# Modulated Fourier and recurrent mixing block, then a product-key expert layer

A Trainium2 kernel in Tile, and a series of changes to it. Each change is traced through the code, then its result is given.

The kernel loads input, gate and output weights through two-slot `raw` tags, splits each matrix into high and low halves, and multiplies them on the Tensor engine as three products per term; modulation weights come through `raw` or `b` tiles and are multiplied unsplit. The first phase keeps its working tiles in 35 slots of tag `b`: normalised inputs, the `hx` pairs, gates, decays, scans and Fourier tiles. `in_order` fixes the sync queue for the first loads and then the Tensor, Scalar and Vector engines to program order, while GpSimd runs beside them under generated semaphores. The second phase scores product keys, takes top candidates, and sums expert rows, partly through dense groups (`phase_a`, `phase_v`) and partly through gathered rows run as `jobs` between the group steps.

## The inputs

The reference program's inputs, by name, type and shape:

~~~text
x: float32 [1, 512, 1024]
c: float32 [1, 1024]
ctx: float32 [1, 256, 1024]
c_ctx: float32 [1024]
w_mod: float32 [1, 1024, 6144]
b_mod: float32 [1, 6144]
norm1_g: float32 [1, 1024]
w_in: float32 [1, 1024, 1536]
conv_w: float32 [1, 4, 512]
conv_b: float32 [1, 512]
lru_w_a: float32 [1, 2, 8, 64, 64]
lru_b_a: float32 [1, 2, 512]
lru_w_x: float32 [1, 2, 8, 64, 64]
lru_b_x: float32 [1, 2, 512]
lru_lambda: float32 [1, 2, 512]
fourier_out_g: float32 [1, 512]
lru_out_g: float32 [1, 512]
w_out: float32 [1, 1024, 1024]
norm2_g: float32 [1, 1024]
peer_w_q: float32 [1, 1024, 2048]
peer_sub_keys: float32 [1, 8, 2, 128, 128]
peer_u: float32 [1, 16384, 1024]
peer_v: float32 [1, 16384, 1024]
final_norm_g: float32 [1024]
~~~

## The kernel

This version passes the check below. Parts that the changes do not touch are left out, as marked.

~~~python
import itertools
from contextlib import ExitStack
import numpy as np
import concourse.bass as bass
import concourse.tile as tile
from concourse import mybir
F32 = mybir.dt.float32
F32R = mybir.dt.float32r
F16 = mybir.dt.float16
U32 = mybir.dt.uint32
I32 = mybir.dt.int32
AF = mybir.ActivationFunctionType
ALU = mybir.AluOpType
P = 128
T = 512
C = 256
L = C + T
ND = 8
NB = 4
EPS = 1e-6
GSC = 8192.0
ROWLEN = [16, 8, 5, 4, 3, 2, 2, 2] + [1] * 8
START = [sum(ROWLEN[:r]) for r in range(16)]
NCAND = 50
TC = 16
TG = 160
TB = TG - P
QB = P // TB
TD = T - TG
NCH = TD // TC
NSP = 5
JG = 8
NG = P // JG
V_BMOD, V_N1, V_N2, V_FN, V_CW, V_CB, V_BA, V_BX, V_LAM, V_FG, V_LG, V_SEL, V_SEL2 = (
    0, 48, 56, 64, 72, 88, 92, 100, 108, 116, 120, 124, 132)
NV = 136
NBUF = 35
NACT = 20
NW = 8
RA, RV, RS = 15, 13, 11
PASSING = (2, 5)
KEPT = (2, 5, 7)
def build(tc, xT, ctxT, c2t, vecs, wm, wu, wf, wg, wgate, wo, wq, keys, u, v, urow, vrow,
# ... lines 44 to 46 left out
    V, S, G, PE = nc.vector, nc.scalar, nc.gpsimd, nc.tensor
    es = ExitStack()
    cpool = es.enter_context(tc.tile_pool(name="const", bufs=1))
    xpool = es.enter_context(tc.tile_pool(name="xres", bufs=1))
    raws = es.enter_context(tc.tile_pool(name="raw", bufs=2))
    wspl = es.enter_context(tc.tile_pool(name="wsplit", bufs=2))
    psum = es.enter_context(tc.tile_pool(name="psum", bufs=1, space=bass.MemoryType.PSUM))
    dpool = es.enter_context(tc.tile_pool(name="dram", bufs=1, space=bass.MemoryType.DRAM))
    def act(o, i, f, bias=None, scale=None, **kw):
        if bias is not None:
            kw["bias"] = bias
        if scale is not None:
            kw["scale"] = scale
        return S.activation(o, i, f, **kw)
    def after(ins, prev, why):
        if prev is not None:
            tc.add_manual_dep(ins, prev.name,
                              mybir.DependencyInfo(mybir.DependencyClass.NoSync,
                                                   mybir.DependencyReason.DATA), reason=why)
    last = [None]
    def traced():
        return nc.cur_bb.bb.instructions
    def in_order(first, engines):
        ins = traced()
        k = next(n for n in reversed(range(len(ins))) if ins[n] is first)
        prev = {}
        for i in list(ins[k:]):
            if i.engine in engines:
                after(i, prev.get(i.engine), "program order")
                prev[i.engine] = i
        return ins[-1], prev
    def hold_back(mark, engines):
        at, prev = mark
        ins = traced()
        k = next(n for n in reversed(range(len(ins))) if ins[n] is at)
        for i in list(ins[k + 1:]):
            if i.engine in engines and i.engine in prev:
                after(i, prev[i.engine], "program order")
    def tact(*a, **kw):
        ins = act(*a, **kw).ins
        after(ins, last[0], "activation table order")
        last[0] = ins
    def pst(tag="ps", n=512, dt=F32):
        return psum.tile([P, n], dt, tag=tag, name="ps_" + tag, bufs={"ps": 5, "pm": 1, "pa": 2}[tag])
    def load(ap, st="", cuts=1):
        t = raws.tile([P, 2048], F32, tag="raw" + st, name="raw")
        n = 2048 // cuts
        for c in range(cuts):
            nc.sync.dma_start(t[:, c * n:(c + 1) * n], ap[:, c * n:(c + 1) * n])
        return t
    lo_ins = [None]
    lo_by = [G]
    def split(dst, src, lo_eng=None):
        act(dst[0], src, AF.Copy)
        lo_ins[0] = (lo_eng or V).tensor_tensor(dst[1], src, dst[0].bitcast(F32), op=ALU.subtract).ins
        return dst
    def split_w(raw, h, lo_eng=None, st=""):
        return split((wspl.tile([P, 1024], F32R, tag="whi" + st, name="whi"),
                      wspl.tile([P, 1024], F32R, tag="wlo" + st, name="wlo")),
                     raw[:, h * 1024:(h + 1) * 1024], lo_eng)
    def mm3(ps, a, b, start, stop):
        PE.matmul(ps, a[0], b[0], start=start, stop=False)
        PE.matmul(ps, a[0], b[1], start=False, stop=False)
        PE.matmul(ps, a[1], b[0], start=False, stop=stop)
    def cut(pair, sl):
        return pair[0][:, sl], pair[1][:, sl]
    vec = cpool.tile([P, NV], F32, name="vec")
    first_load = nc.sync.dma_start(vec, vecs).ins
    ones = cpool.tile([P, P], F32, name="ones")
    V.memset(ones, 1.0)
    epst = cpool.tile([P, 1], F32, name="epst")
    V.memset(epst, EPS)
    mods = cpool.tile([P, 48], F32, name="mods")
    modc = cpool.tile([P, 16], F32, name="modc")
    def rsqrt(r, m, ss, n):
        tact(r, ss, AF.Abs_reciprocal_sqrt, bias=epst, scale=1.0 / n)
        V.tensor_scalar(m, ss, 1.0 / n, EPS, op0=ALU.mult, op1=ALU.add)
        V.scalar_tensor_tensor(m, m, -0.5, r, op0=ALU.mult, op1=ALU.mult)
        V.tensor_tensor(m, m, r, op=ALU.mult)
        V.scalar_tensor_tensor(r, m, 1.5, r, op0=ALU.add, op1=ALU.mult)
    px = ExitStack()
    xspool = px.enter_context(tc.tile_pool(name="xsp", bufs=1, side="right"))
    x2 = [(xpool if d in KEPT else xspool).tile([P, T], F32, name=f"x{d}") for d in range(ND)]
    rstd2 = xspool.tile([P, T], F32, name="rstd2")
    p1 = ExitStack()
    bp = p1.enter_context(tc.tile_pool(name="b", bufs=NBUF))
    p1c = p1.enter_context(tc.tile_pool(name="p1c", bufs=1))
    def bt(dt=F32, n=L):
        return bp.tile([P, n], dt, tag="b", name="b")
    def bt2(n):
        return bt(F32R, n), bt(F32R, n)
    cc = cpool.tile([P, ND, 2], F32, name="cc")
    nc.sync.dma_start(cc, c2t)
    gel2 = p1c.tile([P, 1024], F32, name="gel2")
    cc32 = cpool.tile([P, ND, 32], F32, name="cc32")
    V.memset(cc32, 0.0)
    ahead = {n: [bt()[:, :512] for j in range(4)] for n in range(4, 8)}
    xn = [bt() for d in range(ND)]
    rawm = {}
    def mod_load(n, st=""):
        t = load(wm[n // 8, n % 8], st)
        rawm[n] = [t[:, j * 512:(j + 1) * 512] for j in range(4)]
    def mod_load_b(n):
        rawm[n] = ahead.get(n) or [bt()[:, :512] for j in range(4)]
        for j, t in enumerate(rawm[n]):
            nc.sync.dma_start(t, wm[n // 8, n % 8, :, j * 512:(j + 1) * 512])
    for d in range(ND):
        nc.sync.dma_start(x2[d], xT[d])
    for n in range(4):
        mod_load(n, ("", "U")[n % 2])
    for d in range(ND):
        nc.sync.dma_start(xn[d][:, :C], ctxT[d])
    rawu = {0: load(wu[0], cuts=2)}
    for n in range(4, 8):
        mod_load_b(n)
    rawu[1] = load(wu[1], "U")
    graw = load(wgate)
    in_order(first_load, (nc.sync.engine,))
    start = traced()[-1]
    lam = vec[:, V_LAM:V_LAM + 8]
    sp, e_, s_, q_, z8, n8 = (cpool.tile([P, 8], F32, name=n) for n in ("sp", "e_", "s_", "q_", "z8", "n8"))
    tact(e_, lam, AF.Abs)
    tact(e_, e_, AF.Exp, scale=-1.0)
    sg = cpool.tile([P, ND, 2], F32, name="sg")
    tact(sg, cc, AF.Sigmoid)
    V.tensor_tensor(cc32[:, :, 0:2], cc, sg, op=ALU.mult)
    modp = {}
    def mod_mm(n):
        t = rawm.pop(n)
        if n < 8 or n >= 16:
            m, first, final = -1 - n // 4, n % 4 == 0, n % 4 == 3
            ds = [2 * (n % 4) + j // 2 for j in range(4)]
        else:
            m, first, final = n // 8, n % 8 == 0, n % 8 == 7
            ds = [n % 8] * 4
        if first:
            modp[m] = pst("pm")
        for j in range(4):
            PE.matmul(modp[m][32 * j:32 * j + 32], cc32[:, ds[j]], t[j], start=first, stop=final)
    def half_turned(n):
        sb = bt(F32, 512)
        act(sb, modp[-1 - n // 4], AF.Copy)
        pT = pst("pa", 32)
        for b in range(4):
            PE.matmul(pT[:, 4 * b:4 * b + 4], sb[:, b * P:(b + 1) * P], vec[:, V_SEL2:V_SEL2 + 4], start=True, stop=True)
        return pT[:, :16].rearrange("p (b j z) -> p z j b", b=4, j=2)
    def half_biased(pv, o, outs):
        for k, mm in enumerate(outs):
            V.tensor_tensor(mm[:, o:o + 8].rearrange("p (j b) -> p j b", j=2), pv[:, k],
                            vec[:, V_BMOD + o:V_BMOD + o + 8].rearrange("p (j b) -> p j b", j=2), op=ALU.add)
    def mod_out(m):
        sb = bt(F32, 512)
        act(sb, modp[m], AF.Copy)
        pT = pst("pa", 32)
        for b in range(4):
            PE.matmul(pT[:, 8 * b:8 * b + 8], sb[:, b * P:(b + 1) * P], vec[:, V_SEL:V_SEL + 8], start=True, stop=True)
        pv = pT.rearrange("p (b j z) -> p z j b", b=4, j=4)
        sl = slice(16 * m, 16 * m + 16)
        V.tensor_tensor(mods[:, sl].rearrange("p (j b) -> p j b", j=4), pv[:, 0],
                        vec[:, V_BMOD + 16 * m:V_BMOD + 16 * m + 16].rearrange("p (j b) -> p j b", j=4), op=ALU.add)
    hx = []
    rstd = bt()
    m = bt()
    def mean_squares(src, n, ss, ds):
        for d in ds:
            sq = gel2[:, d % (1024 // n) * n:][:, :n]
            act(sq[:, :n], src[d], AF.Square)
            if n == T:
                if d % 2 == 0:
                    even = sq
                    continue
                V.tensor_tensor(sq[:, :n], sq[:, :n], even[:, :n], op=ALU.add)
            PE.matmul(ss[:, :n], ones, sq[:, :n], start=(d < 2 if n == T else d == 0), stop=(d == ND - 1))
    sx, sc = slice(C, L), slice(0, C)
    ssx, ssc = pst(), pst()[:, :C]
# ... lines 222 to 235 left out
    V.tensor_scalar(n8, sp, -8.0, None, op0=ALU.mult)
    for n in range(4):
        mod_mm(n)
    half_biased(half_turned(3), 8, (mods, modc))
    A1 = cpool.tile([P, 2, ND], F32, name="A1")
    for z, mm in enumerate((mods, modc)):
        V.scalar_tensor_tensor(A1[:, z], mm[:, 8:16], 1.0, vec[:, V_N1:V_N1 + 8], op0=ALU.add, op1=ALU.mult)
    def hx_norm(d, z, src, sl):
        V.scalar_tensor_tensor(xn[d][:, sl], src, A1[:, z, d:d + 1], rstd[:, sl], op0=ALU.mult, op1=ALU.mult)
# ... lines 245 to 248 left out
    for d in range(ND):
        hx_norm(d, 1, xn[d][:, sc], sc)
    mod_mm(4)
    mod_mm(5)
    wpu = [split_w(rawu[0], h) for h in range(2)]
    mod_mm(6)
    mod_mm(7)
    half_biased(half_turned(7), 0, (mods, modc))
    parts = ((sc, modc), (sx, mods))
    def hx_high(d):
        hx.append(bt2(L))
        for sl, mm in parts:
            act(hx[d][0][:, sl], xn[d][:, sl], AF.Identity, bias=mm[:, d:d + 1])
    def hx_low(d):
        for sl, mm in parts:
            V.scalar_tensor_tensor(hx[d][1][:, sl], xn[d][:, sl], mm[:, d:d + 1], hx[d][0][:, sl].bitcast(F32),
                                   op0=ALU.add, op1=ALU.subtract)
    pss0 = [(pst(), pst()) for h in range(2)]
    def u_mm(pss, wps, d):
        for h in range(2):
            a = cut(wps[h], slice(d * P, (d + 1) * P))
            mm3(pss[h][0][:, :C], a, cut(hx[d], slice(0, C)), d == 0, d == ND - 1)
            mm3(pss[h][1], a, cut(hx[d], slice(C, L)), d == 0, d == ND - 1)
# ... lines 272 to 275 left out
    wpu1 = [split_w(rawu[1], h, V, "U") for h in range(2)]
    opened = in_order(start, (PE.engine, S.engine, V.engine))
    pads = []
    for n in range(2):
        pad = p1c.tile([P, 259 + 8 * 67], F32, name=f"pad{n}")
        G.memset(pad, 0.0)
        pads.append(pad)
    def u_evac(k, psc, psx):
        pad = pads[k % 2]
        act(pad[:, 2:258], psc[:, :C], AF.Copy)
        act(pad[:, 259:].rearrange("p (r w) -> p r w", r=8)[:, :, 2:66],
            psx.rearrange("p (r w) -> p r w", r=8), AF.Copy)
# ... lines 288 to 306 left out
    def y_split(k):
        split(ys[k][1], ys[k][0])
# ... lines 309 to 312 left out
    def gates(k):
        w, h = k // 2, k % 2
        y, yp = ys[k]
        for dr in range(2):
            gt = []
            for g in range(2):
                o = ((dr * 2 + g) * 2 + h) * P
                a = cut(gp[w], slice(o, o + P))
                psc = pst()
                psx = pst()
                mm3(psc[:, :C], a, cut(yp, slice(0, C)), True, True)
                mm3(psx, a, cut(yp, slice(C, L)), True, True)
                r = bt()
                o = (V_BA if g == 0 else V_BX) + 4 * dr + k
                tact(r[:, :C], psc[:, :C], AF.Sigmoid, bias=vec[:, o:o + 1])
                tact(r[:, C:], psx, AF.Sigmoid, bias=vec[:, o:o + 1])
                gt.append(r)
            G.tensor_tensor(gt[1], gt[1], y, op=ALU.mult)
            rr[k, dr], xx[k, dr] = gt
    aa = {}
    def decays(ks):
        for k in ks:
            for dr in range(2):
                o = 4 * dr + k
                r = rr[k, dr]
                a = aa[k, dr] = bt()
                tact(a, r, AF.Exp, scale=n8[:, o:o + 1])
                tact(r, r, AF.Tanh, scale=z8[:, o:o + 1])
                a2 = bt()
                V.tensor_tensor(a2, a, a, op=ALU.mult)
                V.scalar_tensor_tensor(r, a2, 1.0, r, op0=ALU.add, op1=ALU.mult)
    def scans(ks):
        for k in ks:
            for dr in range(2):
                r, xi, a = rr[k, dr], xx[k, dr], aa[k, dr]
                tact(r, r, AF.Sqrt)
                V.tensor_tensor(xi, xi, r, op=ALU.mult)
                if dr == 0:
                    V.tensor_tensor_scan(r, a, xi, 0.0, op0=ALU.mult, op1=ALU.add)
                    hsum.append(r)
                else:
                    V.tensor_tensor_scan(r[:, C - 1::-1], a[:, C - 1::-1], xi[:, C - 1::-1], 0.0,
                                         op0=ALU.mult, op1=ALU.add)
                    V.tensor_tensor_scan(r[:, L - 1:C - 1:-1], a[:, L - 1:C - 1:-1], xi[:, L - 1:C - 1:-1],
                                         r[:, 0:1], op0=ALU.mult, op1=ALU.add)
                    V.tensor_tensor(hsum[-1][:, C:], hsum[-1][:, C:], r[:, C:], op=ALU.add)
    c64_sb = p1c.tile([P, 2, 2, P], F32R, name="c64_sb")
# ... lines 360 to 363 left out
    def gate_weights(k):
        w, h = k // 2, k % 2
        if h == 0:
            rawg[0] = load(wg[w], "U")
        wpg[k] = split_w(rawg[0], h, V, "U")
    def gate_branch(k):
        ps = pst("pa")
        for d in range(ND):
            mm3(ps, cut(wpg[k], slice(d * P, (d + 1) * P)), cut(hx[d], slice(C, L)), d == 0, d == ND - 1)
        t = gel2[:, k * 512:(k + 1) * 512] if k < 2 else bt(F32, 512)
        act(t, ps, AF.Copy)
        gel.append(t)
    def u_block(k):
        pss = (pst(), pst())
        for d in range(ND):
            a = cut(wpu1[k % 2], slice(d * P, (d + 1) * P))
            mm3(pss[0][:, :C], a, cut(hx[d], slice(0, C)), d == 0, d == ND - 1)
            mm3(pss[1], a, cut(hx[d], slice(C, L)), d == 0, d == ND - 1)
        u_evac(k, *pss)
    def mod_cols(w, st=""):
        mod_load(8 + w, st)
        if w:
            mod_mm(7 + w)
        if w == 8:
            mod_out(1)
# ... lines 389 to 406 left out
    mod_cols(1)
    gate_branch(0)
    gate_weights(2)
    y_split(3)
    gp[1] = split_w(graw, 1)
    decays([0, 1])
    gate_branch(1)
    gate_weights(3)
    scans([0, 1])
    mod_cols(2)
    gate_branch(2)
    gate_branch(3)
    gates(2)
    gates(3)
    mod_cols(3)
    fps = [pst() for _ in range(4)]
    rawf = [load(wf[w]) for w in range(2)]
    def f_weights(k):
        return split_w(rawf[k // 2], k % 2)
    def f_mm(k, wp):
        for e in range(2):
            d = 2 * k + e
            b = cut(wp, slice(e * 512, (e + 1) * 512))
            for t4 in range(4):
                mm3(fps[t4], cut(hx[d], slice(C + t4 * P, C + (t4 + 1) * P)), b, d == 0, d == ND - 1)
    f0 = f_weights(0)
    f1 = f_weights(1)
    mod_cols(4, "U")
    mod_cols(5, "U")
    decays([2])
    f_mm(0, f0)
    f0 = f_weights(2)
    decays([3])
    f_mm(1, f1)
    mod_cols(6, "U")
    f1 = f_weights(3)
    scans([2])
    f_mm(2, f0)
    f_mm(3, f1)
    raw = load(dft, "U")
    dsb = [split_w(raw, s, V, "U") for s in range(2)]
    rawo = [load(wo[w]) for w in range(2)]
    def out_weights(k):
        wp = split_w(rawo[k // 2], k % 2, V, ("", "U")[k // 2 % 2])
        if k % 2 and k < 4:
            rawo.append(load(wo[2 + k // 2]))
        return wp
    fs = [split(bt2(512), fps[t4]) for t4 in range(4)]
    scans([3])
    Ys = []
    def dft_seq(k):
        ps = pst()
        for s in range(2):
            for t4 in range(4):
                a = cut(fs[t4], slice(k * P, (k + 1) * P))
                mm3(ps[:, s * 256:(s + 1) * 256], a, cut(dsb[s], slice(t4 * 256, (t4 + 1) * 256)), t4 == 0, t4 == 3)
        return split(bt2(512), ps)
    def dft_head(k, ab):
# ... lines 465 to 470 left out
        Y = bt(F32, 512)
# ... lines 472 to 477 left out
    def scaled_split(src, col):
        hi, lo = bt2(512)
        act(hi, src, AF.Copy, scale=col)
        V.scalar_tensor_tensor(lo, src, col, hi.bitcast(F32), op0=ALU.mult, op1=ALU.subtract)
        return hi, lo
    def dft_out(k, Y):
        Ys.append(scaled_split(Y, vec[:, V_FG + k:V_FG + k + 1]))
    def dft_sum(k, Y):
        act(Y, Y, AF.Square)
        if k:
            G.tensor_tensor(Y0, Y0, Y, op=ALU.add)
# ... lines 489 to 523 left out
    mr = []
    def rec_norm(k):
        rx = hsum[k][:, C:]
        V.tensor_tensor(rx, rx, r, op=ALU.mult)
        mr.append(scaled_split(rx, vec[:, V_LG + k:V_LG + k + 1]))
    def out_mm(k, wp, ms):
        pss = []
        for e in range(2):
            ps = pst("ps")
            for c in range(NB):
                o = (e * 4 + c) * P
                mm3(ps, cut(wp, slice(o, o + P)), ms[c], c == 0, c == NB - 1)
            pss.append(ps)
        return pss
    def out_add(k, pss, r=None):
        for e in range(2):
            d = 2 * (k % 4) + e
            if r is None:
                V.scalar_tensor_tensor(x2[d], pss[e], mods[:, 16 + d:17 + d], x2[d], op0=ALU.mult, op1=ALU.add)
            else:
                t = bt(F32, 512)
                V.scalar_tensor_tensor(t, pss[e], mods[:, 16 + d:17 + d], r, op0=ALU.mult, op1=ALU.mult)
                G.tensor_tensor(x2[d], x2[d], t, op=ALU.add)
    sq2 = bt(F32, 512)
    ss2 = []
    def x2_sums(k):
        if k == 3:
            ss2.append(pst("pa"))
        for e in range(2):
            d = 2 * k + e
            sq = bt(F32, 512) if d else sq2
            act(sq, x2[d], AF.Square)
            if d == ND - 1:
                PE.matmul(ss2[0], ones, sq, start=False, stop=True)
            elif d == ND - 2:
                PE.matmul(ss2[0], ones, sq2, start=True, stop=False)
                PE.matmul(ss2[0], ones, sq, start=False, stop=False)
            elif d:
                G.tensor_tensor(sq2, sq2, sq, op=ALU.add)
    psk = {}
    for k in range(8):
        psk[k] = out_mm(k, wpo[k], Ys if k < 4 else mr)
        if k == 1:
            ssf, ssr = pst("pa"), pst("pa")
            PE.matmul(ssf, ones, Y0, start=True, stop=True)
            PE.matmul(ssr, ones, sqr, start=True, stop=True)
            rF = bt(F32, 512)
            rsqrt(rF, bt(F32, 512), ssf, 512)
            r = bt(F32, 512)
            rsqrt(r, bt(F32, 512), ssr, 512)
            out_add(0, psk[0], rF)
        if k:
# ... lines 576 to 580 left out
        if 0 < k < 3:
            rec_norm(2 * k - 2)
            rec_norm(2 * k - 1)
        if k < 3:
            mod_cols(9 + k, "U")
        if k == 3:
            mod_mm(19)
            half_biased(half_turned(19), 32, (mods,))
        if k in (3, 4):
            mod_load_b(14 + 2 * k)
            mod_load_b(15 + 2 * k)
        if k == 5:
            raw0 = load(wq[0])
        if k == 6:
            wpq = [split_w(raw0, p, V) for p in range(2)]
    x2_sums(3)
    rsqrt(rstd2, bt(F32, 512), ss2[0], 1024)
    for n in range(20, 24):
        mod_mm(n)
    last_gates = half_turned(23)
    in_order(start, (PE.engine, S.engine, V.engine))
    if "x2" in dbg:
        for d in range(ND):
            nc.sync.dma_start(dbg["x2"][d], x2[d])
    hold_back(opened, (S.engine, V.engine, PE.engine))
    p1.close()
    if "stop1" in dbg:
        for d in range(ND):
            nc.sync.dma_start(out[d], x2[d])
        es.close()
        return
    hp = es.enter_context(tc.tile_pool(name="h2", bufs=1))
    ap_ = es.enter_context(tc.tile_pool(name="acts", bufs=3))
    pt0 = ExitStack()
    tp = pt0.enter_context(tc.tile_pool(name="tmp", bufs=4))
    A2 = hp.tile([P, ND], F32, name="A2")
    V.tensor_scalar(A2, mods[:, 32:40], 1.0, None, op0=ALU.add)
    V.tensor_tensor(A2, A2, vec[:, V_N2:V_N2 + 8], op=ALU.mult)
    eyeR = hp.tile([P, P], F32R, name="eyeR")
    G.dma_start(eyeR, eye)
    def tmp():
        return tp.tile([P, T], F32, tag="sq", name="sq")
    h2 = []
    for d in range(ND):
        xn = tmp()
        hi, lo = hp.tile([P, T], F32R, name=f"h2h{d}"), hp.tile([P, T], F32R, name=f"h2l{d}")
        shift = mods[:, 24 + d:25 + d]
        V.scalar_tensor_tensor(xn, x2[d], A2[:, d:d + 1], rstd2, op0=ALU.mult, op1=ALU.mult)
        act(hi, xn, AF.Identity, bias=shift)
        V.scalar_tensor_tensor(lo, xn, shift, hi.bitcast(F32), op0=ALU.add, op1=ALU.subtract)
        h2.append((hi, lo))
    half_biased(last_gates, 40, (mods,))
    pt0.close()
    X2d = dpool.tile([ND, P, T], F32, name="X2d")
    for d in range(ND):
        if d not in KEPT:
            nc.sync.dma_start(X2d[d], x2[d])
    px.close()
    gx = tc.tile_pool(name="gx", bufs=1)
    gxp = es.enter_context(gx)
    eidx = gxp.tile([P, P], I32, name="eidx")
    gw = gxp.tile([P, P], F32, name="gw")
    dots = gxp.tile([P, P], F32, name="dots")
    eidxB = gxp.tile([P, P // QB], I32, name="eidxB")
    gwB = gxp.tile([P, P // QB], F32, name="gwB")
    dotsB = gxp.tile([P, P // QB], F32, name="dotsB")
    pt = ExitStack()
    tpool = pt.enter_context(tc.tile_pool(name="tok", bufs=1))
    pq = ExitStack()
    qp = pq.enter_context(tc.tile_pool(name="q", bufs=2))
    def transposed(n):
        return tpool.tile([P, T], F16, name=n)
    posT, i1T, i2T, ghT, glT = (transposed(n) for n in ("posT", "i1T", "i2T", "ghT", "glT"))
    M = qp.tile([P, 4, 2, 8, 16], F32, name="M", bufs=1)
    I = qp.tile([P, 4, 2, 8, 16], U32, name="I", bufs=1)
    SC = qp.tile([P, 4, 8, 16], F32, name="SC", bufs=1)
    PO = qp.tile([P, 4, 8, 16], U32, name="PO", bufs=1)
    def top16(src, n, vals, idx):
        V.max(vals[:, 0:8], src)
        V.max_index(idx[:, 0:8], vals[:, 0:8], src)
        rest = qp.tile([P, n], F32, tag=f"rest{n}", name="rest")
# ... lines 662 to 664 left out
    def scores(h, p, kp, qT):
        sc = qp.tile([P, T], F32, tag="sc", name="sc")
        for b in range(2):
            ps = pst().rearrange("p (t c) -> p t c", t=2)
            for t in range(2):
                a = cut(qT, slice((2 * b + t) * P, (2 * b + t + 1) * P))
                PE.matmul(ps[:, t], a[0], kp[:, p].rearrange("p c k -> p (c k)"), start=True, stop=False)
                PE.matmul(ps[:, t, :P], a[1], kp[:, p, 0], start=False, stop=True)
            sc2 = qp.tile([P, 2, 256], F32, tag="sc2", name="sc2")
            act(sc2, ps, AF.Copy)
            G.tensor_tensor(sc[:, b * 256:(b + 1) * 256].rearrange("p (t k) -> p t k", t=2),
                            sc2[:, :, :P], sc2[:, :, P:], op=ALU.add)
        for t4 in range(4):
            top16(sc[:, t4 * P:(t4 + 1) * P], P, M[:, t4, p, h], I[:, t4, p, h])
        if p == 0:
            return
        cand = qp.tile([P, 4, NCAND], F32, tag="cand", name="cand")
        s1 = M[:, :, 0, h]
        s2 = M[:, :, 1, h]
        for a in range(8):
            n = ROWLEN[a]
            V.tensor_tensor(cand[:, :, START[a]:START[a] + n], s2[:, :, 0:n],
                            s1[:, :, a:a + 1].to_broadcast([P, 4, n]), op=ALU.add)
        V.tensor_tensor(cand[:, :, 42:50], s1[:, :, 8:16], s2[:, :, 0:1].to_broadcast([P, 4, 8]), op=ALU.add)
        for t4 in range(4):
            top16(cand[:, t4], NCAND, SC[:, t4, h], PO[:, t4, h])
    def turn(n):
        return ("", "U")[n % 2]
    def act_tile():
        return ap_.tile([P, JG // 2, TD], F32, tag="act", name="act")
    def steps_a(g, lo_eng, done):
        for w in range(JG // 2):
            raw = load(u[g * (JG // 2) + w], "U" if lo_eng else turn(w))
            for h in range(2):
                wp = split_w(raw, h, lo_by[0] if lo_eng else None, "U" if lo_eng else turn(h))
                ps = pst("pa")
                for d in range(ND):
                    mm3(ps[:, :TD], cut(wp, slice(d * P, (d + 1) * P)), cut(h2[d], slice(TG, T)),
                        d == 0, d == ND - 1)
                if w % 2 == 0 and h == 0:
                    at = act_tile()
                act(at[:, (2 * w + h) % 4], ps[:, :TD], AF.Gelu_apprx_tanh)
                if w % 2 and h:
                    done(g, w // 2, at)
                yield
    Ad = dpool.tile([NSP, 2, P, JG // 2 * TD], F32, name="Ad")
    def spill(g, z, at):
        nc.sync.dma_start(Ad[g, z], at.rearrange("p j t -> p (j t)"))
    spilled = itertools.chain.from_iterable(steps_a(g, G, spill) for g in range(NSP))
    late = None
    for h in range(8):
        raw = load(wq[h]) if h else None
        kraw = qp.tile([P, 256], F32, tag="kraw", name="kraw")
        nc.sync.dma_start(kraw, keys[h])
        kp = qp.tile([P, 2, 2, P], F32R, tag="kp", name="kp")
        split((kp[:, :, 0], kp[:, :, 1]), kraw.rearrange("p (s k) -> p s k", s=2), G)
        for p in range(2):
            wp = split_w(raw, p, G) if h else wpq[p]
            ps = pst()
            for d in range(ND):
                mm3(ps, cut(wp, slice(d * P, (d + 1) * P)), h2[d], d == 0, d == ND - 1)
            qT = split((qp.tile([P, T], F32R, tag="qhi", name="qhi"),
                        qp.tile([P, T], F32R, tag="qlo", name="qlo")), ps)
            if late:
                scores(*late)
            if p:
                next(spilled)
            late = (h, p, kp, qT)
    scores(*late)
    SCv = SC.rearrange("p a h k -> p (a h) k")
    EX = qp.tile([P, 32, 16], F32, name="EX", bufs=1)
    Z = qp.tile([P, 32], F32, name="Z", bufs=1)
    V.tensor_tensor(EX, SCv, SCv[:, :, 0:1].to_broadcast([P, 32, 16]), op=ALU.subtract)
    act(EX, EX, AF.Exp)
    V.tensor_reduce(Z, EX, axis=mybir.AxisListType.X, op=ALU.add)
    V.reciprocal(Z, Z)
    V.scalar_tensor_tensor(EX, EX, GSC, Z[:, :, None].to_broadcast([P, 32, 16]), op0=ALU.mult, op1=ALU.mult)
    GH = qp.tile([P, 4, P], F16, name="GH", bufs=1)
    GL = qp.tile([P, 4, P], F16, name="GL", bufs=1)
    EXv = EX.rearrange("p (a h) k -> p a (h k)", a=4)
    V.tensor_copy(GH, EXv)
    V.tensor_tensor(GL, EXv, GH, op=ALU.subtract)
    V.tensor_copy(gw, EXv[:, 0])
    NS = P // QB
    for q in range(QB):
        nc.sync.dma_start(gwB[q * TB:(q + 1) * TB], EXv[0:TB, 1, q * NS:(q + 1) * NS])
    IH = qp.tile([P, 4, 2, P], F16, name="IH", bufs=1)
    V.tensor_copy(IH, I.rearrange("p a s h k -> p a s (h k)"))
    PH = qp.tile([P, 4, P], F16, name="PH", bufs=1)
    V.tensor_copy(PH, PO.rearrange("p a h k -> p a (h k)"))
    selt = qp.tile([P, 33, P], F16, name="selt", bufs=1)
    nc.sync.dma_start(selt, sel)
    ident = selt[:, 32]
    r1T = qp.tile([P, T], F16, name="r1T", bufs=1)
    r2T = qp.tile([P, T], F16, name="r2T", bufs=1)
# ... lines 760 to 765 left out
    def gather_idx(dst, rT, base, terms, cond, op):
# ... lines 767 to 769 left out
        def add(k, t):
            PE.matmul(acc, ident, t, start=(k == 0), stop=(k == n - 1))
        for k, (c, thr) in enumerate(terms):
# ... lines 773 to 777 left out
            t = qp.tile([P, T], F16, tag="lk", name="lk", bufs=3)
# ... lines 779 to 788 left out
    bT = qp.tile([P, T], F16, name="bT", bufs=1)
# ... lines 790 to 792 left out
    for a in range(1, 8):
        m = qp.tile([P, T], F16, tag="bm", name="bm", bufs=1)
# ... lines 795 to 797 left out
    for b, n, e in ((0, P, eidx), (1, TB, qp.tile([TB, P], I32, name="eB", bufs=1))):
# ... lines 799 to 802 left out
        e2 = qp.tile([P, P], F32, tag="e2", name="e2", bufs=2)
# ... lines 804 to 809 left out
    op_ = po.enter_context(tc.tile_pool(name="oh", bufs=2))
    lo_by[0] = V
    iof = raws.tile([P, P, 2], F32, tag="raw", name="iof")
    G.iota(iof, pattern=[[1, P], [0, 2]], base=0, channel_multiplier=0, allow_small_or_imprecise_dtypes=True)
    io = op_.tile([P, P, 2], F16, name="io", bufs=1)
    V.tensor_copy(io, iof)
    Gd = dpool.tile([NG, P, NCH, JG * TC], F32, name="Gd")
    PR = [P, TC // 2, P, 2]
    iob = io[:, None].to_broadcast(PR)
    for ch in range(NCH):
        sl = slice(TG + ch * TC, TG + (ch + 1) * TC)
        def row(t):
            return t[:, sl].rearrange("p (q r) -> p q r", r=2)[:, :, None, :].to_broadcast(PR)
        X0 = op_.tile(PR, F16, tag="X0", name="X0")
        Y0 = op_.tile(PR, F16, tag="Y0", name="Y0", bufs=1)
        Y1 = op_.tile(PR, F16, tag="Y1", name="Y1")
        Y2 = op_.tile(PR, F16, tag="Y2", name="Y2")
# ... lines 827 to 830 left out
        stg = op_.tile([P, P, TC], F32, tag="stg", name="stg")
# ... lines 832 to 845 left out
    wpool = es.enter_context(tc.tile_pool(name="wts", bufs=NW // 2))
    gpool = es.enter_context(tc.tile_pool(name="gts", bufs=2))
    rp = es.enter_context(tc.tile_pool(name="rows", bufs=6))
    class Weights:
        def __init__(self, g, at=None):
            self.gt = gpool.tile([P, NCH, JG, TC], F32, tag="gt", name="gt")
# ... lines 852 to 866 left out
        def make(self):
            j = len(self.ws)
            if j < JG:
                if self.n == j:
                    self.mul()
                if j % 2 == 0:
                    self.pair = split((wpool.tile([P, 2, TD], F32R, tag="wh", name="wh"),
                                       wpool.tile([P, 2, TD], F32R, tag="wl", name="wl")),
                                      self.at[j // 4][:, j % 4:j % 4 + 2])
                self.ws.append((self.pair[0][:, j % 2], self.pair[1][:, j % 2]))
    res = {}
    def phase_v(g, cur, nxt=None):
        first, final = g == order[0], g == order[-1]
        for j in range(JG):
            cur.make()
        ws = cur.ws
        for w in range(4):
            raw = load(v[4 * g + w], turn(w))
            for h in range(2):
# ... lines 886 to 902 left out
                if nxt:
                    nxt.mul()
                if not final:
                    some_rows()
        return sq if final else None
    order = [(NSP + g) % NG for g in range(NG)]
    foldR = rp.tile([P, TB], F32R, name="foldR", bufs=1)
    for q in range(QB):
        G.dma_start(foldR[q * TB:(q + 1) * TB], eye[0:TB, 0:TB])
    def token_rows(name, pick):
        r = rp.tile([P, 1024], F32, name=name, bufs=1)
        for z in range(2):
            ps = pst()
            for k in range(4):
                o = ps[:, k * P:(k + 1) * P]
                for c, t in enumerate(pick(4 * z + k)):
                    PE.matmul(o, t, eyeR, start=(c == 0), stop=(c == 1))
            act(r[:, z * 512:(z + 1) * 512], ps, AF.Copy)
        return r
    def repeated(d):
        t = rp.tile([P, 1024], F32R, tag="row", name="row")
        for c in range(2):
            act(t[:, c * P:(c + 1) * P].rearrange("p (q t) -> p q t", q=QB),
                h2[d][c][:, None, P:TG].to_broadcast([P, QB, TB]), AF.Copy)
            yield t[:, c * P:(c + 1) * P]
    hrow = token_rows("hrow", lambda d: [h[:, 0:P] for h in h2[d]])
    hrowB = token_rows("hrowB", repeated)
    oacc = rp.tile([P, 1024], F32, name="oacc", bufs=1)
    oaccB = rp.tile([P, 1024], F32, name="oaccB", bufs=1)
    A = (eidx, dots, gw, hrow, oacc)
    B = (eidxB, dotsB, gwB, hrowB, oaccB)
    pace = [None]
    def fetch(tab, e, s):
        t = rp.tile([P, 1024], F32, tag="row", name="row")
        G.indirect_dma_start(out=t, out_offset=None, in_=tab,
                             in_offset=bass.IndirectOffsetOnAxis(ap=e[:, s:s + 1], axis=0))
        return t
    def row_u(X, s):
        e, dt, _, hr, _ = X
        t = fetch(urow, e, s)
        ins = V.scalar_tensor_tensor(t, t, 1.0, hr, op0=ALU.mult, op1=ALU.mult, accum_out=dt[:, s:s + 1])
        after(ins.ins, pace[0], "rows spread over the groups")
    def row_w(X, sl):
        dv, gv = X[1][:, sl], X[2][:, sl]
        act(dv, dv, AF.Gelu_apprx_tanh)
        V.scalar_tensor_tensor(gv, gv, 1.0 / GSC, dv, op0=ALU.mult, op1=ALU.mult)
    def row_v(X, s):
        e, _, g, _, o = X
        t = fetch(vrow, e, s)
        if s == 0:
            ins = V.tensor_scalar(o, t, g[:, s:s + 1], None, op0=ALU.mult)
        else:
            ins = V.scalar_tensor_tensor(o, t, g[:, s:s + 1], o, op0=ALU.mult, op1=ALU.add)
        after(ins.ins, pace[0], "rows spread over the groups")
# ... lines 957 to 964 left out
    def tmp2():
        return rp.tile([P, 1024], F32, tag="row", name="row")
    def sum_squares(acc, d, sl, n):
        sq = tmp2()[:, :n] if d else acc[:, :n]
        act(sq, x2[d][:, sl], AF.Square)
        if 0 < d < ND - 1:
            G.tensor_tensor(acc[:, :n], acc[:, :n], sq, op=ALU.add)
        return sq
    def finish(acc, sq, sl, n):
        ss = pst("pa")
        PE.matmul(ss[:, :n], ones, acc[:, :n], start=True, stop=False)
        PE.matmul(ss[:, :n], ones, sq, start=False, stop=True)
        m = tmp2()
        r = tmp2()
        for d in (1, 3, 5):
            act(x2[d][:, sl], x2[d][:, sl], AF.Copy, scale=vec[:, V_FN + d:V_FN + d + 1])
        rsqrt(r[:, :n], m[:, :n], ss[:, :n], 1024)
        for d in range(ND):
            xd = x2[d][:, sl]
            if d in (1, 3, 5):
                G.tensor_tensor(xd, xd, r[:, :n], op=ALU.mult)
            else:
                V.scalar_tensor_tensor(xd, xd, vec[:, V_FN + d:V_FN + d + 1], r[:, :n], op0=ALU.mult, op1=ALU.mult)
            nc.sync.dma_start(out[d][:, sl], xd)
    def rows_done():
        for o, r, sl in ((oaccB, foldR, slice(P, TG)), (oacc, eyeR, slice(0, P))):
            hl = split([rp.tile([P, 1024], F32R, tag="row", name="row") for _ in range(2)], o)
            for d in range(ND):
                ps = pst("pa")
                for c in range(2):
                    PE.matmul(ps[:, sl], hl[c][:, d * P:(d + 1) * P], r, start=(c == 0), stop=(c == 1))
                xd = x2[d][:, sl]
                V.scalar_tensor_tensor(xd, ps[:, sl], mods[:, 40 + d:41 + d], xd, op0=ALU.mult, op1=ALU.add)
        for d in range(ND):
            sq = sum_squares(hrow, d, slice(0, TG), TG)
        finish(hrow, sq, slice(0, TG), TG)
    share = [0] * JG
    for g in order[:-1]:
        share += ([RA] * JG if NSP <= g < NG - 1 else []) + ([RV] if g >= NSP else [RS]) * ND
    place = [0]
    for n in share:
        place.append(place[-1] + n)
    place = [len(jobs) * n // place[-1] for n in place]
    step = [0]
    def some_rows():
        k = step[0]
        step[0] += 1
        pace[0] = lo_ins[0]
        for f, *a in jobs[place[k]:place[k + 1]]:
            f(*a)
        if k == len(share) - 1:
            rows_done()
    def phase_a(g, cur=None):
        at = []
        for _ in steps_a(g, None, lambda g, z, t: at.append(t)):
            if cur:
                cur.make()
            some_rows()
        return at
    cur = Weights(NSP, phase_a(NSP))
    for g in order:
        if NSP <= g < NG - 1:
            nxt = Weights(g + 1, phase_a(g + 1, cur))
        else:
            nxt = Weights((g + 1) % NG) if g != order[-1] else None
            if g == order[-2]:
                xr = gpool.tile([P, NCH, JG, TC], F32, tag="gt", name="gt").rearrange("p c j t -> p (c j t)")
                for k, d in enumerate(d for d in range(ND) if d not in KEPT):
                    x2[d] = xr[:, k * T:(k + 1) * T]
                    nc.sync.dma_start(x2[d], X2d[d])
        sq = phase_v(g, cur, nxt)
        cur = nxt
    finish(oacc, sq, slice(TG, T), TD)
    es.close()
def r12(a):
    a = np.ascontiguousarray(a, dtype=np.float32)
    b = a.view(np.uint32).astype(np.uint64)
    b = (b + 0x7FF + ((b >> 12) & 1)) & 0xFFFFF000
    return b.astype(np.uint32).view(np.float32)
def hilo(c):
    hi = r12(c.astype(np.float32))
    return hi, r12((c - hi.astype(np.float64)).astype(np.float32))
def prep(i):
    a = {}
    a["xT"] = i["x"][0].T.reshape(ND, P, T)
    a["ctxT"] = i["ctx"][0].T.reshape(ND, P, C)
    cols = lambda z: z.reshape(-1, P).T
    a["vecs"] = np.concatenate([cols(z) for z in (
        i["b_mod"][0], i["norm1_g"][0], i["norm2_g"][0], i["final_norm_g"], i["conv_w"][0],
        i["conv_b"][0], i["lru_b_a"][0], i["lru_b_x"][0], i["lru_lambda"][0],
        i["fourier_out_g"][0], i["lru_out_g"][0])]
                               + [np.eye(P, dtype=np.float32).reshape(P, 4, 32)[:, :, :2].reshape(P, 8)]
                               + [np.eye(P, dtype=np.float32).reshape(P, 2, 2, 32)[..., :2].sum(1).reshape(P, 4)], 1)
    a["c2t"] = np.stack([i["c"][0], i["c_ctx"]]).reshape(2, ND, P).transpose(2, 1, 0)
    wm = np.array(i["w_mod"][0].reshape(ND, P, 3, 2048).transpose(2, 0, 1, 3))
    for m, o in ((0, -1), (2, 1)):
        wm[m] = (i["w_mod"][0][:, 2048 * m:2048 * m + 2048].reshape(4, 2, P, 2, 1024)[:, :, :, ::o]
                 .transpose(3, 0, 2, 1, 4).reshape(ND, P, 2048))
    a["wm"] = wm
    w = i["w_in"][0]
    st = lambda m: m.reshape(ND, P, 2, 2, P).transpose(2, 1, 3, 0, 4).reshape(2, P, 2048)
    a["wf"] = w[:, :512].reshape(2, 4, P, 512).transpose(0, 2, 1, 3).reshape(2, P, 2048)
    a["wu"] = st(w[:, 512:1024])
    a["wg"] = st(w[:, 1024:])
    gt = np.zeros((P, 2, 2, 2, 2, P), np.float32)
    for g, n in enumerate(("lru_w_a", "lru_w_x")):
        z = i[n][0].reshape(2, 2, 2, 2, 64, 64)
        for s in range(2):
            gt[64 * s:64 * s + 64, :, :, g, :, 64 * s:64 * s + 64] = z[:, :, :, s].transpose(3, 1, 0, 2, 4)
    a["wgate"] = gt.reshape(P, 2048)
    a["wo"] = (i["w_out"][0].reshape(2, 4, P, 2, 4, P).transpose(0, 3, 2, 4, 1, 5)
               .reshape(4, P, 2048))
    a["wq"] = i["peer_w_q"][0].reshape(ND, P, 8, 2, P).transpose(2, 1, 3, 0, 4).reshape(8, P, 2048)
    a["keys"] = i["peer_sub_keys"][0].transpose(0, 3, 1, 2).reshape(8, P, 256)
    a["u"] = i["peer_u"][0].reshape(P, 64, 2, ND, P).transpose(1, 4, 2, 3, 0).reshape(64, P, 2048)
    a["v"] = (i["peer_v"][0].reshape(P, NG, JG, 4, 2, P).transpose(1, 3, 0, 4, 2, 5)
              .reshape(NG * 4, P, 2048))
    a["urow"] = i["peer_u"][0]
    a["vrow"] = i["peer_v"][0]
# ... lines 1084 to 1100 left out
def consts_sel():
    s = np.zeros((16, P, P), np.float32)
    for a in range(16):
        for h in range(8):
            s[a, h * 16 + a, h * 16:h * 16 + 16] = 1
    z = np.concatenate([s[:1], s[1:] - s[:-1], s, np.eye(P, dtype=np.float32)[None]])
    return z.transpose(1, 0, 2).astype(np.float16)
NAMES = ["xT", "ctxT", "c2t", "vecs", "wm", "wu", "wf", "wg", "wgate", "wo", "wq", "keys",
         "u", "v", "urow", "vrow", "dft", "c64", "sel", "eye"]
def kernel(**inputs):
# ... lines 1111 to 1116 left out
    args = [nc.dram_tensor(n, arr[n].shape, _mybir.dt.from_np(arr[n].dtype), kind="ExternalInput").ap()
            for n in NAMES]
    o = nc.dram_tensor("out", (ND, P, T), F32, kind="ExternalOutput").ap()
# ... lines 1120 to 1124 left out
~~~

## The check

Each version is built for the chip and then run in the instruction-level simulator with its race detector on. The run must end, and the outputs must be finite and agree with the reference within bounds. A version can fail by a data race (a PSUM bank conflict among them), a semaphore race, a deadlock, NaN or inf, wrong values, a read of memory that it has not written, or a refusal by the build. The simulator fills memory that was never written with NaN and refuses most reads of bytes that still belong to an earlier tile. Tile gives a tile its slot at its first write; tiles of one tag take their slots in the order in which the code first writes them, while other ready work may be reordered; a deadlock over slots is found when the kernel is built.

## Change 1, to the kernel above

~~~diff
--- before.py
+++ after.py
@@ -415,7 +415,6 @@
     scans([0, 1])
     mod_cols(2)
     gate_branch(2)
-    gate_branch(3)
     gates(2)
     gates(3)
     mod_cols(3)
@@ -434,6 +433,7 @@
     mod_cols(4, "U")
     mod_cols(5, "U")
     decays([2])
+    gate_branch(3)
     f_mm(0, f0)
     f0 = f_weights(2)
     decays([3])
@@ -524,7 +524,7 @@
     mr = []
     def rec_norm(k):
         rx = hsum[k][:, C:]
-        V.tensor_tensor(rx, rx, r, op=ALU.mult)
+        G.tensor_tensor(rx, rx, r, op=ALU.mult)
         mr.append(scaled_split(rx, vec[:, V_LG + k:V_LG + k + 1]))
     def out_mm(k, wp, ms):
         pss = []
~~~

The change moves `gate_branch(3)` from before `gates(2)` to after `decays([2])` and gives the multiply in `rec_norm` to GpSimd. Two things are to be checked: whether `wpg[3]`, `hx` and a slot of each tag it needs are available to `gate_branch(3)` at its new place in the fixed program order, and whether `rx` and `r` lie in SBUF and are ordered across engines around the GpSimd multiply.

`gate_weights(3)` makes `wpg[3]` in tags `whiU` and `wloU` ahead of both places. The lines between split only through `f_weights`, in tag `whi`, and the next `"U"` split is `dsb`, after `f_mm(3)`. `hx` is still read by `f_mm(0)`, which follows the new place. `pst("pa")` has two slots, and no line between takes one, since `mod_cols` calls `mod_out` only for `w == 8`. The `b` tiles held there are 16 of `hx`, `gel[2]`, two in `hsum`, eight of `rr` and `xx`, two of `aa` and at most two `a2`: 31. The new `t` makes 32 of 35. No line between reads `gel`.

`rx` is a column range of an `hsum` tile and `r` is `bt(F32, 512)`. Both lie in SBUF, so the rule on the Trainium skill's PSUM page that GpSimd cannot touch PSUM is kept. `rsqrt` writes `r` at `k == 1`, before `rec_norm` is called. `in_order` leaves GpSimd out, but the framework tracks its read of `r` and write of `rx`, so the Scalar and Vector reads in `scaled_split` wait for it.

Verdict: it passes the check.

Result: the version passed the check.

## Change 2, on top of change 1

~~~diff
--- before.py
+++ after.py
@@ -140,16 +140,10 @@
     gel2 = p1c.tile([P, 1024], F32, name="gel2")
     cc32 = cpool.tile([P, ND, 32], F32, name="cc32")
     V.memset(cc32, 0.0)
-    ahead = {n: [bt()[:, :512] for j in range(4)] for n in range(4, 8)}
     xn = [bt() for d in range(ND)]
     rawm = {}
     def mod_load(n, st=""):
-        t = load(wm[n // 8, n % 8], st)
-        rawm[n] = [t[:, j * 512:(j + 1) * 512] for j in range(4)]
-    def mod_load_b(n):
-        rawm[n] = ahead.get(n) or [bt()[:, :512] for j in range(4)]
-        for j, t in enumerate(rawm[n]):
-            nc.sync.dma_start(t, wm[n // 8, n % 8, :, j * 512:(j + 1) * 512])
+        rawm[n] = load(wm[n // 8, n % 8], st)
     for d in range(ND):
         nc.sync.dma_start(x2[d], xT[d])
     for n in range(4):
@@ -158,7 +152,7 @@
         nc.sync.dma_start(xn[d][:, :C], ctxT[d])
     rawu = {0: load(wu[0], cuts=2)}
     for n in range(4, 8):
-        mod_load_b(n)
+        mod_load(n, ("U", "")[n % 2])
     rawu[1] = load(wu[1], "U")
     graw = load(wgate)
     in_order(first_load, (nc.sync.engine,))
@@ -173,7 +167,7 @@
     modp = {}
     def mod_mm(n):
         t = rawm.pop(n)
-        if n < 8 or n >= 16:
+        if n < 8:
             m, first, final = -1 - n // 4, n % 4 == 0, n % 4 == 3
             ds = [2 * (n % 4) + j // 2 for j in range(4)]
         else:
@@ -182,16 +176,17 @@
         if first:
             modp[m] = pst("pm")
         for j in range(4):
-            PE.matmul(modp[m][32 * j:32 * j + 32], cc32[:, ds[j]], t[j], start=first, stop=final)
-    def half_turned(n):
+            PE.matmul(modp[m][32 * j:32 * j + 32], cc32[:, ds[j]], t[:, j * 512:(j + 1) * 512],
+                      start=first, stop=final)
+    def mod_first(z):
         sb = bt(F32, 512)
-        act(sb, modp[-1 - n // 4], AF.Copy)
+        act(sb, modp[-1 - z], AF.Copy)
         pT = pst("pa", 32)
         for b in range(4):
             PE.matmul(pT[:, 4 * b:4 * b + 4], sb[:, b * P:(b + 1) * P], vec[:, V_SEL2:V_SEL2 + 4], start=True, stop=True)
-        return pT[:, :16].rearrange("p (b j z) -> p z j b", b=4, j=2)
-    def half_biased(pv, o, outs):
-        for k, mm in enumerate(outs):
+        pv = pT[:, :16].rearrange("p (b j z) -> p z j b", b=4, j=2)
+        o = 8 - 8 * z
+        for k, mm in enumerate((mods, modc)):
             V.tensor_tensor(mm[:, o:o + 8].rearrange("p (j b) -> p j b", j=2), pv[:, k],
                             vec[:, V_BMOD + o:V_BMOD + o + 8].rearrange("p (j b) -> p j b", j=2), op=ALU.add)
     def mod_out(m):
@@ -209,7 +204,7 @@
     m = bt()
     def mean_squares(src, n, ss, ds):
         for d in ds:
-            sq = gel2[:, d % (1024 // n) * n:][:, :n]
+            sq = bt()
             act(sq[:, :n], src[d], AF.Square)
             if n == T:
                 if d % 2 == 0:
@@ -236,7 +231,7 @@
     V.tensor_scalar(n8, sp, -8.0, None, op0=ALU.mult)
     for n in range(4):
         mod_mm(n)
-    half_biased(half_turned(3), 8, (mods, modc))
+    mod_first(0)
     A1 = cpool.tile([P, 2, ND], F32, name="A1")
     for z, mm in enumerate((mods, modc)):
         V.scalar_tensor_tensor(A1[:, z], mm[:, 8:16], 1.0, vec[:, V_N1:V_N1 + 8], op0=ALU.add, op1=ALU.mult)
@@ -253,7 +248,7 @@
     wpu = [split_w(rawu[0], h) for h in range(2)]
     mod_mm(6)
     mod_mm(7)
-    half_biased(half_turned(7), 0, (mods, modc))
+    mod_first(1)
     parts = ((sc, modc), (sx, mods))
     def hx_high(d):
         hx.append(bt2(L))
@@ -339,7 +334,7 @@
                 tact(a, r, AF.Exp, scale=n8[:, o:o + 1])
                 tact(r, r, AF.Tanh, scale=z8[:, o:o + 1])
                 a2 = bt()
-                V.tensor_tensor(a2, a, a, op=ALU.mult)
+                G.tensor_tensor(a2, a, a, op=ALU.mult)
                 V.scalar_tensor_tensor(r, a2, 1.0, r, op0=ALU.add, op1=ALU.mult)
     def scans(ks):
         for k in ks:
@@ -581,23 +576,16 @@
         if 0 < k < 3:
             rec_norm(2 * k - 2)
             rec_norm(2 * k - 1)
-        if k < 3:
+        if k < 7:
             mod_cols(9 + k, "U")
-        if k == 3:
-            mod_mm(19)
-            half_biased(half_turned(19), 32, (mods,))
-        if k in (3, 4):
-            mod_load_b(14 + 2 * k)
-            mod_load_b(15 + 2 * k)
         if k == 5:
             raw0 = load(wq[0])
         if k == 6:
+            mod_mm(23)
+            mod_out(2)
             wpq = [split_w(raw0, p, V) for p in range(2)]
     x2_sums(3)
     rsqrt(rstd2, bt(F32, 512), ss2[0], 1024)
-    for n in range(20, 24):
-        mod_mm(n)
-    last_gates = half_turned(23)
     in_order(start, (PE.engine, S.engine, V.engine))
     if "x2" in dbg:
         for d in range(ND):
@@ -629,7 +617,6 @@
         act(hi, xn, AF.Identity, bias=shift)
         V.scalar_tensor_tensor(lo, xn, shift, hi.bitcast(F32), op0=ALU.add, op1=ALU.subtract)
         h2.append((hi, lo))
-    half_biased(last_gates, 40, (mods,))
     pt0.close()
     X2d = dpool.tile([ND, P, T], F32, name="X2d")
     for d in range(ND):
@@ -1057,9 +1044,8 @@
                                + [np.eye(P, dtype=np.float32).reshape(P, 2, 2, 32)[..., :2].sum(1).reshape(P, 4)], 1)
     a["c2t"] = np.stack([i["c"][0], i["c_ctx"]]).reshape(2, ND, P).transpose(2, 1, 0)
     wm = np.array(i["w_mod"][0].reshape(ND, P, 3, 2048).transpose(2, 0, 1, 3))
-    for m, o in ((0, -1), (2, 1)):
-        wm[m] = (i["w_mod"][0][:, 2048 * m:2048 * m + 2048].reshape(4, 2, P, 2, 1024)[:, :, :, ::o]
-                 .transpose(3, 0, 2, 1, 4).reshape(ND, P, 2048))
+    wm[0] = (i["w_mod"][0][:, :2048].reshape(4, 2, P, 2, 1024)[:, :, :, ::-1]
+             .transpose(3, 0, 2, 1, 4).reshape(ND, P, 2048))
     a["wm"] = wm
     w = i["w_in"][0]
     st = lambda m: m.reshape(ND, P, 2, 2, P).transpose(2, 1, 3, 0, 4).reshape(2, P, 2048)
~~~

The change loads all modulation weights through `raws`, computes the last third whole through `mod_out(2)`, puts squares in `b` tiles and moves the `a2` multiply to GpSimd. Two things are to be checked: whether the ordered loads through `graw` can each obtain one of two `raw` slots per tag without waiting on later work, and whether `prep`'s `wm[2]` layout matches what `mod_mm` and `mod_out(2)` write into `mods`.

The sync queue fills tag `raw` in the order `n` 0, 2, `rawu[0]`, `n` 5, 7, `graw`, and tag `rawU` in the order `n` 1, 3, 4, 6, `rawu[1]`. With two slots each, `rawu[0]` needs `mod_mm(0)`, `n` 4 to 6 need `mod_mm(1)` to `mod_mm(3)`, `rawu[1]` needs `mod_mm(4)`, and `n` 7 and `graw` take the slots that the splits into `wpu` and `mod_mm(5)` release, in whichever order these end. `wpu` stands after `mod_mm(5)` and before `mod_mm(6)`, so every release precedes the reader of the load it admits. The squares now take `b` slots, but the only `b` tiles on this queue are the eight `xn`, loaded ahead of `rawu[0]`.

`wm[2]` keeps plain order: row block `d`, column `c` of the last 2048. For `n` 16 to 23 `mod_mm` takes the `else` branch, uses `cc32[:, n % 8]`, and puts columns `512*j` onward in partitions `32*j`. `mod_out(2)` turns block `b` of group `j` into `mods` column 32 + 4j + b, the place of column 512j + 128b. All eight terms are added before `mod_out(2)`, and `A2` reads afterwards. `a` and `a2` are `b` tiles in SBUF, so GpSimd may multiply them, and the framework makes the Vector read of `a2` wait for it.

Verdict: it passes the check.

Result: the version passed the check.

## Change 3, on top of change 2

~~~diff
--- before.py
+++ after.py
@@ -407,10 +407,10 @@
     decays([0, 1])
     gate_branch(1)
     gate_weights(3)
-    scans([0, 1])
     mod_cols(2)
     gate_branch(2)
     gates(2)
+    scans([0, 1])
     gates(3)
     mod_cols(3)
     fps = [pst() for _ in range(4)]
@@ -580,9 +580,10 @@
             mod_cols(9 + k, "U")
         if k == 5:
             raw0 = load(wq[0])
-        if k == 6:
+        if k == 7:
             mod_mm(23)
             mod_out(2)
+        if k == 6:
             wpq = [split_w(raw0, p, V) for p in range(2)]
     x2_sums(3)
     rsqrt(rstd2, bt(F32, 512), ss2[0], 1024)
@@ -714,9 +715,10 @@
                         qp.tile([P, T], F32R, tag="qlo", name="qlo")), ps)
             if late:
                 scores(*late)
-            if p:
+            if p or h == 0:
                 next(spilled)
             late = (h, p, kp, qT)
+    next(spilled)
     scores(*late)
     SCv = SC.rearrange("p a h k -> p (a h) k")
     EX = qp.tile([P, 32, 16], F32, name="EX", bufs=1)
@@ -912,12 +914,13 @@
             act(t[:, c * P:(c + 1) * P].rearrange("p (q t) -> p q t", q=QB),
                 h2[d][c][:, None, P:TG].to_broadcast([P, QB, TB]), AF.Copy)
             yield t[:, c * P:(c + 1) * P]
-    hrow = token_rows("hrow", lambda d: [h[:, 0:P] for h in h2[d]])
-    hrowB = token_rows("hrowB", repeated)
+    def make_rows():
+        B.append(token_rows("hrowB", repeated))
+        A.append(token_rows("hrow", lambda d: [h[:, 0:P] for h in h2[d]]))
     oacc = rp.tile([P, 1024], F32, name="oacc", bufs=1)
     oaccB = rp.tile([P, 1024], F32, name="oaccB", bufs=1)
-    A = (eidx, dots, gw, hrow, oacc)
-    B = (eidxB, dotsB, gwB, hrowB, oaccB)
+    A = [eidx, dots, gw, oacc]
+    B = [eidxB, dotsB, gwB, oaccB]
     pace = [None]
     def fetch(tab, e, s):
         t = rp.tile([P, 1024], F32, tag="row", name="row")
@@ -925,7 +928,7 @@
                              in_offset=bass.IndirectOffsetOnAxis(ap=e[:, s:s + 1], axis=0))
         return t
     def row_u(X, s):
-        e, dt, _, hr, _ = X
+        e, dt, _, _, hr = X
         t = fetch(urow, e, s)
         ins = V.scalar_tensor_tensor(t, t, 1.0, hr, op0=ALU.mult, op1=ALU.mult, accum_out=dt[:, s:s + 1])
         after(ins.ins, pace[0], "rows spread over the groups")
@@ -934,7 +937,7 @@
         act(dv, dv, AF.Gelu_apprx_tanh)
         V.scalar_tensor_tensor(gv, gv, 1.0 / GSC, dv, op0=ALU.mult, op1=ALU.mult)
     def row_v(X, s):
-        e, _, g, _, o = X
+        e, _, g, o = X[:4]
         t = fetch(vrow, e, s)
         if s == 0:
             ins = V.tensor_scalar(o, t, g[:, s:s + 1], None, op0=ALU.mult)
@@ -983,8 +986,8 @@
                 xd = x2[d][:, sl]
                 V.scalar_tensor_tensor(xd, ps[:, sl], mods[:, 40 + d:41 + d], xd, op0=ALU.mult, op1=ALU.add)
         for d in range(ND):
-            sq = sum_squares(hrow, d, slice(0, TG), TG)
-        finish(hrow, sq, slice(0, TG), TG)
+            sq = sum_squares(A[4], d, slice(0, TG), TG)
+        finish(A[4], sq, slice(0, TG), TG)
     share = [0] * JG
     for g in order[:-1]:
         share += ([RA] * JG if NSP <= g < NG - 1 else []) + ([RV] if g >= NSP else [RS]) * ND
@@ -1001,14 +1004,17 @@
             f(*a)
         if k == len(share) - 1:
             rows_done()
-    def phase_a(g, cur=None):
+    def phase_a(g, cur=None, once=None):
         at = []
         for _ in steps_a(g, None, lambda g, z, t: at.append(t)):
+            if once:
+                once()
+                once = None
             if cur:
                 cur.make()
             some_rows()
         return at
-    cur = Weights(NSP, phase_a(NSP))
+    cur = Weights(NSP, phase_a(NSP, None, make_rows))
     for g in order:
         if NSP <= g < NG - 1:
             nxt = Weights(g + 1, phase_a(g + 1, cur))
~~~

The change moves `scans([0, 1])` behind `gates(2)`, delays `mod_out(2)`, draws two more `spilled` steps early and builds `hrow` and `hrowB` inside `phase_a`. Two things are to be checked: whether the 35 `b` slots cover the tiles of `gates(2)` while `rr`, `xx` and `aa` for `k` 0 and 1 are live, and whether `A` and `B` hold their rows before any job unpacks them.

At `gates(2)` the live `b` tiles are these. `hx` holds 16, since `f_mm` reads it later. `rr` and `xx` hold four for each of `k` 0 and 1, together 8. `decays([0, 1])` left four in `aa`. `ys[2]` and `ys[3]` are a `y` with a high and a low half each, 6 in all. `gate_branch(2)` put `gel[2]` in one. The sum is 35, every slot.

The first `r = bt()` of `gates(2)` is the 36th, and a Scalar sigmoid writes it. Scalar is held to program order. The tiles of `k` 0 and 1, but for the two that go into `hsum`, are freed by `scans([0, 1])`, whose `tact(r, r, AF.Sqrt)` now follows that sigmoid. `ys[2]` is freed only when `gates(2)` ends. Unread results fill the five `ps` slots at the third gate, so Tensor never reaches `mod_mm(10)`, and `rawf` finds both `raw` slots held by `n` 10 and 11.

`A` and `B` are in order, since `once()` appends entry 4 ahead of `some_rows()`. The build stops with a deadlock.

Verdict: it deadlocks.

Result: the version deadlocked.

~~~text
DeadlockException: Deadlock detected!
Tile raw_1006 (needed by I-1007, InstDMACopy from kernel.py::95) is waiting for a slot of tag 'raw' (without tag= or offset=, a tile's tag is its name) of pool 'raw' (bufs=2); all of that tag's slots are held by raw_855, raw_996.
Tile b_896 (needed by I-897, InstActivation from kernel.py::60) is waiting for a slot of tag 'b' (without tag= or offset=, a tile's tag is its name) of pool 'b' (bufs=35); all of that tag's slots are held by b_332, b_333, b_350, b_351, b_368, b_369, b_386, b_387, b_404, b_405, b_422, b_423, b_440, b_441, b_458, b_459, b_588, b_599, b_611, b_622, b_628, b_637, b_638, b_705, b_716, b_728, b_739, b_745, b_754, b_755, b_801, b_807, b_813, b_819, b_886.
[cut]
~~~
